# A change to a kernel

A Trainium2 kernel in raw Bass. Each change is traced through the code before it is run; then its result is given, and at the end why.

## The inputs

From the reference program:

~~~python
D_MODEL = 1024
BATCH = 1
SEQ = 256
DEPTH = 1
GRID_W = 64
CTX_LEN = 256
N_HEADS = 4
D_KEY = D_MODEL // 2
D_VAL = D_MODEL
HEAD_K = D_KEY // N_HEADS
HEAD_V = D_VAL // N_HEADS
DECAY_RANK = 16
DECAY_TAU = 16.0
CHUNK = 64
D_CONV = D_MODEL
CONV_W = 3
D_FF = ((-(-8 * D_MODEL // 3)) + 255) // 256 * 256
EPS = 1e-6
IN_SPLITS = (D_KEY, D_KEY, D_VAL, D_VAL, 2 * DECAY_RANK, D_CONV, D_CONV, D_CONV, D_MODEL, D_MODEL)
N_IN = sum(IN_SPLITS)
Q_BLOCK = 128
D_FF_2 = 2816
FFN_RES_WEIGHT = 0.5
ADA_SUBLAYERS = 3
ADA_WIDTH = ADA_SUBLAYERS * 3 * D_MODEL
MLA_HEADS = 8
MLA_Q_RANK = 256
MLA_KV_RANK = 128
MLA_NOPE = 64
MLA_ROPE = 32
MLA_V = 64
ROPE_THETA = 10000.0
CA_HEADS = 8
CA_HEAD_DIM = 64
CA_LEFT_CHUNKS = 8
CA_BAND = CA_LEFT_CHUNKS + 1
MAX_REL_DIST = 256
CA_WIDTH = CA_HEADS * CA_HEAD_DIM
MLA_OUT_WIDTH = MLA_HEADS * MLA_V
W_IN_COLS = MLA_Q_RANK + MLA_KV_RANK + MLA_ROPE + 3 * CA_WIDTH + 2 * D_MODEL
NEG_INF = -1e30
_drawn_inputs = setup_inputs
def setup_inputs(seed=0):
    out = dict(first_inputs(seed))
    for name, value in second_inputs(seed + 1).items():
        if name != "x":
            out[name + "_2"] = value
    return out
def setup_inputs(seed=0):
    import zlib
    import numpy as np
    out = dict(_drawn_inputs(seed))
    spreads = {}
    factors = {'ctx': 2.909,
     'c_ctx': 4.092,
     'b_ada': 4.261,
     'g_mix': 6.292,
     'w_dec_up': 3.168,
     'b_dec': 38.377,
     'g_head': 64.0,
     'g_ffn': 29.118,
     'g_final': 2.794,
     'mla_q_norm_2': 8.0,
     'mla_kv_norm_2': 3.252,
     'rel_bias_2': 4.617,
     'ffn2_norm_2': 3.999}
    for name, (base, spread) in spreads.items():
        noise = np.random.default_rng([zlib.crc32(name.encode()), seed]).standard_normal(out[name].shape)
        drawn = base * np.exp(spread * noise) if base else spread * noise
        out[name] = __import__('jax').numpy.asarray(drawn.astype(out[name].dtype))
    for name, factor in factors.items():
        out[name] = (out[name] * factor).astype(out[name].dtype)
    return out
~~~

## The kernel

This version passes the check below. Parts that the changes do not touch are left out, as marked.

~~~python
import math
from contextlib import ExitStack
import concourse.bass as bass
from concourse import mybir
F32 = mybir.dt.float32
F32R = mybir.dt.float32r
U32 = mybir.dt.uint32
I32 = mybir.dt.int32
ALU = mybir.AluOpType
ACT = mybir.ActivationFunctionType
AX = mybir.AxisListType
P = 128
D = 1024
T = 256
TT = T // P
KD = D // P
EPS = 1e-6
H1, HK, HV = 4, 128, 256
RANK = 16
# ... lines 20 to 24 left out
NOPE, ROPE, VD = 64, 32, 64
HR = ROPE // 2
QH = NOPE + ROPE
NEG = -1e30
QR, KVR = 256, 128
UC = 256
RING = 3
# ... lines 32 to 49 left out
    banks, held, before = [], {}, []
    for n, (kind, m) in enumerate(plan):
        if n == 0:
            b = [0]
        elif kind in DUAL:
            b = [4, 7] if n % 2 == 0 else [5, 6]
        elif kind in ("uq", "ukv"):
            b = [0, 1, 2, 3]
        elif kind in ("bra", "brb"):
# ... lines 59 to 71 left out
    for kind, _ in plan:
        if kind in DVE_EVACS:
# ... lines 74 to 92 left out
NADA1, NADAF, NADA2 = 16, 10, 12
# ... lines 94 to 102 left out
GATE_UNITS = [0, 12, 24, 36, 48]
NORM_UNITS = {2: (4, 8), 3: (16, 20), 4: (28, 32), 5: (40, 44)}
VEC = {"g_mix": 0, "g_ffn": 8, "ffn1_norm_2": 16, "mix_norm_2": 24, "ffn2_norm_2": 32,
       "b_dec": 40, "w_conv": 48, "mla_q_norm_2": 72, "mla_kv_norm_2": 74}
NVEC = 75
PARTIAL = {2: 0, 5: 2}
BROWS = 48 + 72
ADA2_STEP = [1, 3, 5, 7]
def build(nc, a, out):
    with ExitStack() as ctx:
        def sb(name, shape, dt=F32):
            return ctx.enter_context(nc.sbuf_tensor(name, shape, dt))
        def sem(name):
            return ctx.enter_context(nc.semaphore(name))
        X = sb("X", [P, TT, D])
        raw = [sb(f"raw{i}", [P, KD * UC]) for i in range(RING)]
        whi = [sb(f"whi{i}", [P, KD * UC], F32R) for i in range(RING)]
        wlo = [sb(f"wlo{i}", [P, KD * UC], F32R) for i in range(RING)]
        ada_raw = sb("ada_raw", [P, KD, UC])
# ... lines 122 to 125 left out
        KB = 256
        arena = sb("arena", [P, 87 * KB])
        ones = sb("ones", [P, P])
        twin = [ctx.enter_context(nc.psum_tensor(f"twin{i}", [P, 2, 512], F32)) for i in range(4)]
        bank = [twin[i // 2][:, i % 2, :] for i in range(8)]
        def at(kb, words):
            return arena[:, int(kb * KB):int(kb * KB) + words]
        def at3(kb, *shape):
            n = math.prod(shape)
            v = at(kb, n)
            if len(shape) == 2:
                return v.rearrange("p (a b) -> p a b", a=shape[0])
            if len(shape) == 3:
                return v.rearrange("p (a b c) -> p a b c", a=shape[0], b=shape[1])
            return v
        ident = at(85, P)
# ... lines 142 to 149 left out
        vec = cols(80)
        bcol = cols(BROWS)
        c3 = cols(KD, 3)
        shift = cols(2, KD)
        scale = cols(2, KD)
# ... lines 155 to 159 left out
        one = cols(1)
# ... lines 161 to 165 left out
        acc = at(0, 20 * UC)
        GR = at(20, D)
        ada0 = [at3(8 * j, KD, UC) for j in range(8)]
        ctxX = at3(64, TT, D)
# ... lines 170 to 176 stand in the diff
        sigb = at3(32, KD, T)
        qT1 = at3(40, H1, T)
        kT1 = at3(44, H1, T)
        siga = at3(40, KD, T)
        kTc = at3(48, H1, T)
        Eb = [at(52 + 2 * g, 512) for g in range(4)]
        Lb = [at(60 + 2 * g, 512) for g in range(4)]
# ... lines 184 to 186 left out
        scT = [at3(68 + 2 * x, TT, 2, P) for x in range(2)]
        later_S = [[at(kb, 512) for kb in kbs] for kbs in ((32, 34, 36), (38, 8, 10))]
        Mc, Ml = [at(81, 512), at(68, 512)], [at(83, 512), at(70, 512)]
        Xr = at3(52, TT, D)
        msk64 = at(72, 512)
# ... lines 192 to 198 stand in the diff
        cbS = [Xf[:, 0:512], at(77, 512)]
        ccS = [Xf[:, 512:1024], at(79, 512)]
        uS, yS = Xf[:, 1024:1536], Xf[:, 1536:2048]
        finrow = [at(52, D), at(56, D)]
        start_h = [[at(8 * q + 2 * s, 512).rearrange("p (k t) -> p k t", k=2) for q in range(4)] for s in range(2)]
# ... lines 204 to 222 left out
        U = at(72, 2048)
# ... lines 224 to 241 left out
        landed = [sem(f"landed{i}") for i in range(RING)]
        hi_ready = sem("hi_ready")
        lo_ready = sem("lo_ready")
        unit_used = sem("unit_used")
        act_evac = sem("act_evac")
# ... lines 247 to 259 left out
        dec_in = sem("dec_in")
        xr_in = sem("xr_in")
        u_in = sem("u_in")
# ... lines 263 to 269 stand in the diff
        vec_done = sem("vec_done")
        as_mm = sem("as_mm")
# ... lines 272 to 279 left out
        h_done = sem("h_done")
        h_dve = sem("h_dve")
        hhi_done = sem("hhi_done")
        hlo_done = sem("hlo_done")
        zd_mm = sem("zd_mm")
        z_abs = sem("z_abs")
        z_log = sem("z_log")
        z_min = sem("z_min")
# ... lines 288 to 290 left out
        eq_done = sem("eq_done")
        ek_done = sem("ek_done")
        ktc_tr = sem("ktc_tr")
# ... lines 294 to 368 left out
        def ring(u):
            return u % RING
# ... lines 371 to 422 left out
        def _(sp):
            def load_unit(u, kind, n):
# ... lines 425 to 431 stand in the diff
                sp.dma_start(ada_raw[:], ada_source(n)).then_inc(ada_landed, 16)
            def load_ffn(f):
# ... lines 434 to 437 left out
                def load(u, i, src, k):
                    sp.wait_ge(lo_ready, lin(3, i, u - RING + 1))
                    sp.dma_start(raw[ring(u)][:].rearrange("p (k w) -> p k w", k=k), src)\
                        .then_inc(landed[ring(u)], 16)
# ... lines 442 to 445 left out
                def step(i, m):
# ... lines 447 to 449 left out
                    if f < 2:
# ... lines 451 to 457 left out
                        sp.dma_start(ada_raw[:], w[:, :, piece(UC, i, c0 - UC * m, UC)]).then_inc(ada_landed, 16)
# ... lines 459 to 465 left out
            for s, name in enumerate(("c", "c_ctx", "c_2")):
                src = a[name] if name == "c_ctx" else a[name].rearrange("o n -> (o n)")
                sp.dma_start(craw[:, s, :], src.rearrange("(p k) -> p k", k=KD)).then_inc(c_in, 16)
            def load_start(j):
# ... lines 470 to 475 stand in the diff
                n = math.prod(v.shape) // P
                src = bass.AP(tensor=v.tensor, offset=0, ap=[[P, n], [1, P]])
                sp.dma_start(vrows[r0:r0 + n, :], src).then_inc(vec_in, 16)
# ... lines 479 to 490 stand in the diff
                    load_unit(u, kind, n)
                if (kind, n) == ("gla_out", 0):
# ... lines 493 to 515 left out
            sp.wait_ge(stored, 64)
        def hidden_part(v, m):
# ... lines 518 to 525 stand in the diff
            return 2 * n + q + 1 if q < 2 else 2 * q + n + 1
# ... lines 527 to 544 left out
        def gla_pass(g):
            d, p = divmod(g, 2)
            return d, p, [c if d == 0 else NC - 1 - c for c in range(NC)]
        def middle_and_last(d):
            return (CH // 2 - 1, CH - 1) if d == 0 else (CH // 2, 0)
        def state(g, n):
            return Eb[g] if n == 0 else later_S[g % 2][n - 1]
        def kv_order(g, n):
# ... lines 553 to 558 stand in the diff
        def _(pool):
            n_chain = [0]
            def link(ins):
                n_chain[0] += 1
                ins.then_inc(pool_chain, 1)
                pool.wait_ge(pool_chain, n_chain[0])
# ... lines 565 to 613 left out
            def load_ada(n):
                if n:
# ... lines 616 to 621 stand in the diff
                dst = acc[:, UC * ada_pos(n):UC * ada_pos(n) + UC]
                pool.wait_ge(*ada_landing(n))
                v = ada_raw
                link(nc.gpsimd.tensor_tensor(v[:], v[:], c3[:, :, s:s + 1].to_broadcast([P, KD, UC]), ALU.mult))
# ... lines 626 to 631 stand in the diff
                                    pattern=[[-1, P]], channel_multiplier=1).then_inc(ident_done, 1)
# ... lines 633 to 644 left out
            link(nc.gpsimd.affine_select(out=causal[1][:, 0:CH], in_=causal[1][:, 0:CH], compare_op=ALU.is_ge,
# ... lines 646 to 657 stand in the diff
            for t in range(TT):
                pool.wait_ge(osq_done, t + 1)
                root(orstd[:, 4 * t:4 * t + 4], oss[:, 4 * t:4 * t + 4], HV).then_inc(orstd_done, 1)
            for n in range(8, NADA1):
                adapt(n)
                if n + 1 < NADA1:
                    load_ada(n + 1)
                if n == 8:
                    pool.wait_ge(on_done, 8)
                    gate_bias(0)
            split_norm(2)
            gate_bias(1)
# ... lines 670 to 677 left out
            for j, w in ((0, QR), (1, KVR)):
                pool.wait_ge(act_evac, EV2[j][1])
# ... lines 680 to 689 left out
        def _(act):
            n_chain = [0]
            def link(ins):
                n_chain[0] += 1
                ins.then_inc(act_chain, 1)
# ... lines 695 to 707 stand in the diff
                    if n < 2:
                        act.wait_ge(x_in[n], 16)
                        run(wlo[1 + n][:, D * t:D * t + D], (ctxX if n == 0 else X)[:, t, :], ACT.Square,
# ... lines 711 to 732 left out
            def modulate(n):
                h, (hi, lo) = HF, norm_dest(n)
                act.wait_ge(as_done, n - 1)
                def affine(k, o):
                    return run(o[:, k, :], bank[norm_bank(n, k // 2)][:, k % 2 * T:k % 2 * T + T], ACT.Identity,
                               bias=shift[:, 0, k:k + 1], scale=scale[:, 0, k:k + 1])
# ... lines 739 to 746 left out
            def start_quarter(q):
                h, ks = start_h[1][q], slice(2 * q, 2 * q + 2)
                act.wait_ge(start_mod, q + 1)
                act.wait_ge(tr_done, start_turned(0, q))
                for m in range(2):
                    k = 2 * q + m
                    ins = run(h[:, m, :], bank[norm_bank(0, q)][:, T * m:T * m + T], ACT.Identity,
                              bias=shift[:, 1, k:k + 1], scale=scale[:, 1, k:k + 1])
                ins.then_inc(h_done, 1)
                act.wait_ge(h_done, q + 1)
                run(B_hi[:, ks, :], h).then_inc(hhi_done, 1)
                act.wait_ge(h_dve, q + 1)
                run(A_hi[:, ks, :], start_h[0][q]).then_inc(hhi_done, 1)
# ... lines 760 to 762 left out
            def evac1(u):
                kind, n = P1[u]
                eng, count = EV1[u]
                b = BANKS1[u]
                act.wait_ge(unit_used, u + 1)
# ... lines 768 to 774 stand in the diff
                elif kind == "v":
                    run(v_l[:, :, UC * n:UC * n + UC], b3[0])
                    run(v_c[:, :, UC * n:UC * n + UC], b3[1]).then_inc(act_evac, 1)
                elif kind == "q":
                    run(qT1[:, two, :], b3[0], scale=float(HK) ** -0.5).then_inc(act_evac, 1)
                elif kind in ("cb", "cc"):
                    if n >= 2:
                        act.wait_ge(v_done, n - 1)
                    run((cbS if kind == "cb" else ccS)[n % 2], bank[b[0]][:]).then_inc(act_evac, 1)
                elif kind == "conv_out":
                    run(yT[:, two, :], b3[0]).then_inc(act_evac, 1)
# ... lines 786 to 789 left out
                elif kind in ("ga", "gb"):
                    run((siga if kind == "ga" else sigb)[:, two, :], b3[0], ACT.Sigmoid).then_inc(act_evac, 1)
# ... lines 792 to 798 left out
            def conv_tap(n):
                act.wait_ge(dve_evac, EV1[P1.index(("ch", n))][1])
                for m in range(2):
# ... lines 802 to 816 stand in the diff
                    ins = run(v, v, ACT.Exp, scale=-1.0)
                link(ins)
                for v in (Eb[g], Lb[g], Eb[g + 1], Lb[g + 1]):
                    run(v, v, ACT.Ln, bias=1.0).then_inc(z_log, 1)
            def decays(g):
                d = g // 2
                act.wait_ge(scan_done, g + 1)
                R, E = pair3(Mc[g % 2]), pair3(Eb[g])
                lo, hi = slice(0, T - 1), slice(1, T)
                run(E[:, :, lo] if d == 0 else E[:, :, hi], R[:, :, hi] if d == 0 else R[:, :, lo], ACT.Exp,
                    scale=1.0 / 16).then_inc(ex_done, 1)
# ... lines 828 to 834 left out
            def ctx_key_tokens(g):
                act.wait_ge(ktc_tr, g + 1)
                run(Eb[g], bank[g][:]).then_inc(ktc_sb, 1)
            def scale_state(g, n):
                d, p, order = gla_pass(g)
# ... lines 840 to 842 left out
                for h in range(2):
                    v = S[:, HV * h:HV * h + HV]
                    ins = run(v, v, scale=alpha[:, g, h, c:c + 1])
                ins.then_inc(s_scaled, 1)
# ... lines 847 to 859 stand in the diff
                    decays(3)
# ... lines 861 to 908 left out
            def second():
# ... lines 910 to 953 left out
                for n2 in range(N2):
# ... lines 955 to 970 left out
                    for half in range(2):
# ... lines 972 to 977 left out
                        if slot is not None and slot < NJ:
                            j = slot
                            kind, t, heads = JOBS[j]
                            K = P * (t + 1)
# ... lines 982 to 996 left out
                    if P2[n2] in (("bra", 0), ("bra", 1)):
                        v = (siga2, sigb2)[P2[n2][1]]
                        act.wait_ge(act_evac, EV2[n2 - 1][1] if n2 == P2.index(("bra", 0)) else EV2[n2 - 2][1])
# ... lines 1000 to 1005 left out
            def merge_high(kk, m):
                g = 2 * kk + m
                act.wait_ge(ot_tr, g + 1)
                k = 4 * kk + 2 * m
# ... lines 1010 to 1029 stand in the diff
                    split(u + 2)
                gla_front(u)
# ... lines 1032 to 1059 left out
        def _(pe):
            def mm(o, l, r, start, stop, **kw):
                return nc.tensor.matmul(o, l, r, start=start, stop=stop, **kw)
            def three(o, w, x, stat_w, first, last, **kw):
                (wh, wl), (xh, xl) = w, x
                for j, (p, q) in enumerate(((wh, xh), (wh, xl), (wl, xh))):
                    l, r = (p, q) if stat_w else (q, p)
                    ins = mm(o, l, r, first and j == 0, last and j == 2, **kw)
                return ins
# ... lines 1069 to 1111 left out
            def gate(r):
                g0 = GATE_UNITS[r]
# ... lines 1114 to 1119 left out
            def shift_and_scale(n, b):
                pe.wait_ge(*ada_done(NORM_UNITS[n][1] + 3))
                for x in range(2):
                    for k in range(KD):
                        c = UC * ada_pos(NORM_UNITS[n][x]) + P * k
                        ins = mm(bank[b][:, KD * x + k:KD * x + k + 1], acc[:, c:c + P], one, True, True)
                ins.then_inc(as_mm, 1)
            def wait_banks(u, before, ev):
# ... lines 1128 to 1147 stand in the diff
                    for h in range(2):
                        c = P * (2 * t + h)
                        ins = nc.tensor.transpose(bank[g][:, c:c + P], src[:, h, P * t:P * t + P], ident)
                ins.then_inc(done, 1)
            def ctx_state(g):
                d, p, order = gla_pass(g)
# ... lines 1154 to 1162 left out
            def chunk_state(g, n):
                d, p, order = gla_pass(g)
# ... lines 1165 to 1179 left out
            def scores(g):
# ... lines 1181 to 1184 left out
                for h in range(2):
                    for c in range(NC):
                        for x in range(2):
                            js = CH * c + CH // 2 * x
                            i0, ni = (CH * c, CH) if x == d else (js, CH // 2)
                            r0, c0 = js % P, P * (2 * (c // 2) + h) + i0 % P
# ... lines 1191 to 1193 left out
            def inside_chunks(g):
                d, p, order = gla_pass(g)
# ... lines 1196 to 1201 left out
            def between_chunks(g):
                d, p, order = gla_pass(g)
                q3 = pair3(Qb[g])
                pe.wait_ge(s_scaled, kv_order(g, 2))
                for t in range(TT):
                    for h in range(2):
                        for c in (2 * t, 2 * t + 1):
                            S = state(g, order.index(c))
                            off = CH * (c % 2)
                            ins = mm(bank[2 * t + p][off:off + CH, HV * h:HV * h + HV],
                                     q3[:, h, CH * c:CH * c + CH], S[:, HV * h:HV * h + HV], False, True,
                                     skip_group_check=True)
                ins.then_inc(ox_mm, 1)
# ... lines 1215 to 1224 stand in the diff
                        turn_keys(g, Eb[g], ktc_tr)
                if (u, half) == (U_V + 3, 1):
                    for g in range(4):
                        pe.wait_ge(ktc_sb, g + 1)
                        turn_keys(g, Lb[g], kt_tr)
                slot = 2 * (u - U_Q) + half
                if slot in (0, 1):
                    pe.wait_ge(act_evac, EV1[U_Q - 1][1])
# ... lines 1233 to 1315 left out
            def second():
                def job(slot):
                    if slot < NJ:
                        kind, t, heads = JOBS[slot]
                        K = P * (t + 1)
# ... lines 1321 to 1421 left out
            def after_half(n2, half, job, out_group):
# ... lines 1423 to 1452 left out
                if slot is not None:
                    if slot == 0:
                        pe.wait_ge(qk_sb, 8)
                        pe.wait_ge(act_evac, EV2[P2.index(("ukv", 0))][1])
# ... lines 1457 to 1474 stand in the diff
                    pe.wait_ge(xn_done, 2 * n + t + 1)
                    for q in quarters:
                        if q >= 2:
                            pe.wait_ge((h_done, h_dve)[n], q - 1)
                        for m in range(2):
                            k = 2 * q + m
                            c = T * m + P * t
                            ins = nc.tensor.transpose(bank[norm_bank(n, q)][:, c:c + P], src[:, t, P * k:P * k + P],
# ... lines 1483 to 1499 stand in the diff
                if q == 0:
                    pe.wait_ge(lo_ready, 2)
# ... lines 1502 to 1507 stand in the diff
                                               k == 0 and half == 0, None, False)
# ... lines 1509 to 1540 stand in the diff
                if u < 2:
                    continue
# ... lines 1543 to 1545 left out
                pe.wait_ge(lo_ready, u + 1)
# ... lines 1547 to 1549 left out
                if kind in first and n == 0:
                    first_product(u, bank[b[0]], x, 2, kind in TOKEN_MAJOR, *first[kind]).then_inc(unit_used, 1)
# ... lines 1552 to 1582 left out
        def _(dve):
            n_chain = [0]
            def link(ins):
                n_chain[0] += 1
                ins.then_inc(dve_chain, 1)
                dve.wait_ge(dve_chain, n_chain[0])
            def tt(o, x, y, op):
                return nc.vector.tensor_tensor(o, x, y, op)
            def ts(o, x, s1, s2, op0, op1=ALU.bypass):
                if s2 is None:
                    return nc.vector.tensor_scalar(o, x, s1, None, op0)
                return nc.vector.tensor_scalar(o, x, s1, s2, op0, op1)
            def stt(o, x, sc, y, op0, op1):
# ... lines 1596 to 1606 stand in the diff
                dve.wait_ge(arrived, lin(16, i, count))
# ... lines 1608 to 1628 left out
            def norm(n):
                src, dst = (ctxX if n == 0 else xg if n == 3 else X), norm_source(n)
                for t in range(TT):
# ... lines 1632 to 1647 stand in the diff
            def start_quarter(q):
                ks = slice(2 * q, 2 * q + 2)
                start_columns(q)
                dve.wait_ge(start_mod, q + 1)
                dve.wait_ge(tr_done, start_turned(1, q))
                for m in range(2):
                    k = 2 * q + m
                    ins = ts(start_h[0][q][:, m, :], bank[norm_bank(1, q)][:, T * m:T * m + T],
                             scale[:, 0, k:k + 1], shift[:, 0, k:k + 1], ALU.mult, ALU.add)
                ins.then_inc(h_dve, 1)
                for s, (hi, lo) in ((1, (B_hi, B_lo)), (0, (A_hi, A_lo))):
                    dve.wait_ge(hhi_done, 2 * q + (1 if s else 2))
                    rest(lo[:, ks, :], start_h[s][q], hi[:, ks, :]).then_inc(hlo_done, 2)
# ... lines 1661 to 1758 left out
            def last_residual(u, b, old):
# ... lines 1760 to 1762 left out
                dve.wait_ge(x_part, 2 if old is Xr else 5)
                for t in range(TT):
                    if t == 0:
                        dve.wait_ge(half_out, 1 if old is Xr else 2)
                    else:
                        dve.wait_ge(unit_used, u + 1)
                    ins = tt(T3[:, t, :], bank[1 if t else b][:, 0:UC], GR[:, cs], ALU.mult)
                    if t:
                        ins.then_inc(dve_evac, 1)
                        dve.wait_ge(dve_evac, EV1[u][1] if old is Xr else EV2[u - BASE_P2][1])
# ... lines 1773 to 1795 stand in the diff
                for h in range(2):
# ... lines 1797 to 1799 left out
                    else:
                        ins = nc.vector.tensor_tensor_scan(R3[:, h, :], ones256, E3[:, h, :], 0.0,
# ... lines 1802 to 1808 stand in the diff
                    link(nc.vector.tensor_tensor_scan(L, msk64, M, 0.0, ALU.mult, ALU.add))
                else:
                    link(nc.vector.tensor_tensor_scan(L[:, ::-1], msk64, M[:, ::-1], 0.0, ALU.mult, ALU.add))
# ... lines 1812 to 1832 left out
            def first_state(g):
                d, p, order = gla_pass(g)
# ... lines 1835 to 1858 left out
                    .then_inc(sc_ready, 1)
# ... lines 1860 to 1871 stand in the diff
                    for g in range(4):
# ... lines 1873 to 1968 left out
            def second():
# ... lines 1970 to 2074 left out
                for n2 in range(N2):
# ... lines 2076 to 2108 left out
                        adapt(n, 0, acc[:, UC * ada_pos(n):UC * ada_pos(n) + UC], ADA[n][0])
                    if P2[n2] == ("out2", 0):
# ... lines 2111 to 2126 stand in the diff
                gla_step(2 * (u - 1 - U_Q) + 1)
                if u:
                    split(u + 2)
# ... lines 2130 to 2188 left out
~~~

## The check

Each version is built for the chip and then run in the instruction-level simulator with its race detector on. The run must end, and the outputs must be finite and agree with the reference within bounds. A version can fail by a data race, a semaphore race, a deadlock, NaN or inf, wrong values, a read of memory that it has not written, or a refusal by the build. The simulator fills memory that was never written with NaN and refuses most reads of bytes that still belong to an earlier tile.

## Change 1, to the kernel above

~~~diff
--- before.py
+++ after.py
@@ -170,7 +170,11 @@
         craw = at3(81, 3, KD)
         vrows = at(82, P)
         brows = at(82.5, P)
-        ddT = arena[0:2 * RANK, 20 * KB:22 * KB].rearrange("p (s t) -> p s t", s=2)
+        dd_out = at(20, P)
+        ada_flat = ada_raw[:, :, :].rearrange("p k n -> p (k n)")
+        c_wide = ada_flat[:, 0:KD * 32].rearrange("p (k s) -> p k s", k=KD)
+        start_rows = [ada_flat[:, 256 + P * q:384 + P * q] for q in range(4)]
+        dd_w = ada_flat[:, 768:768 + KD * P].rearrange("p (k w) -> p k w", k=KD)
         v_l = at3(24, TT, D)
         on = v_l
         v_c = at3(32, TT, D)
@@ -192,7 +196,7 @@
         ones256 = at(74, 256)
         causal = [at(75, P), at(75.5, P)]
         ghb = at(76, HV)
-        wdec = arena[0:2 * RANK, 77 * KB:81 * KB].rearrange("p (d n) -> p d n", d=2)
+        wdec = at3(77, 2, 512)
         T0, T1 = at(81, 512), at(83, 512)
         yT = X[:, :, :].rearrange("p t d -> p (t d)").rearrange("p (k t) -> p k t", k=KD)
         Xf = X[:, :, :].rearrange("p t d -> p (t d)")
@@ -263,7 +267,10 @@
         pos_in = sem("pos_in")
         gr_in = sem("gr_in")
         ident_done = sem("ident_done")
+        start_mm = sem("start_mm")
+        start_row = sem("start_row")
         start_cols = sem("start_cols")
+        c_zero = sem("c_zero")
         start_mod = sem("start_mod")
         consts = sem("consts")
         vec_tr = sem("vec_tr")
@@ -425,7 +432,7 @@
                 src, k, w = unit_source(kind, n)
                 if u >= RING:
                     sp.wait_ge(lo_ready, u - RING + 1)
-                dst = raw[ring(u)][:, 0:k * w].rearrange("p (k w) -> p k w", k=k)
+                dst = dd_w if kind == "dd" else raw[ring(u)][:, 0:k * w].rearrange("p (k w) -> p k w", k=k)
                 sp.dma_start(dst, src).then_inc(landed[ring(u)], 16)
             def load_ada(n):
                 sp.wait_ge(*ada_done(n - 1))
@@ -470,6 +477,7 @@
                 sp.dma_start(ada0[j], a["w_ada"][0].rearrange("(p k) n -> p k n", k=KD)[:, :, UC * j:UC * j + UC])\
                     .then_inc(start_ada[j], 16)
             load_start(0)
+            load_start(4)
             sp.dma_start(ctxX, a["ctx"].rearrange(tok, p=P)).then_inc(x_in[0], 16)
             for name, r0 in VEC.items():
                 v = a[name]
@@ -479,12 +487,10 @@
             for name, r0, n in (("b_ada", 0, 48), ("b_ada_2", 48, 72)):
                 src = bass.AP(tensor=a[name].tensor, offset=0, ap=[[P, n], [1, P]])
                 sp.dma_start(brows[r0:r0 + n, :], src).then_inc(vec_in, 16)
-            load_start(4)
             sp.dma_start(X[:], a["x"].rearrange(tok, p=P)).then_inc(x_in[1], 16)
-            load_start(1)
             load_unit(0, *P1[0])
             load_unit(1, *P1[1])
-            for j in (5, 2, 6, 3, 7):
+            for j in (1, 5, 2, 6, 3, 7):
                 load_start(j)
             for u, (kind, n) in enumerate(P1):
                 if u >= 2:
@@ -518,8 +524,6 @@
             return v[:, 2 * (m % 3):2 * (m % 3) + 2, :].rearrange("p a b -> p (a b)")
         def norm_source(n):
             return ctxX if n == 0 else X[:] if n == 1 else XN
-        def dd_part(v):
-            return v[:, 0:KD * P].rearrange("p (k w) -> p k w", k=KD)[:, :, 0:2 * RANK]
         def norm_dest(n):
             return (B_hi, B_lo) if n == 0 else (A_hi, A_lo)
         def start_turned(n, q):
@@ -553,6 +557,11 @@
             return 6 * (g // 2) + 2 * n + g % 2 + 1
         def q_order(g):
             return 2 * (g % 2) + g // 2 + 1
+        def token_halves(v):
+            return v.rearrange("p (t c) -> p t c", t=2)
+        def decay_part(g, s, h):
+            o = T * (g % 2) + P * h
+            return twin[s][:, :, o:o + P]
         def pair3(v):
             return v.rearrange("p (h t) -> p h t", h=2)
         @block.gpsimd
@@ -616,6 +625,7 @@
                     pool.wait_ge(*ada_done(n - 1))
                 else:
                     pool.wait_ge(start_cols, 4)
+                    pool.wait_ge(unit_used, 1)
                 pool.dma_start(ada_raw[:], ada_source(n)).then_inc(ada_landed_p, 16)
             def adapt(n):
                 s = 0 if ADA[n][0] == 0 else 2
@@ -626,6 +636,7 @@
                 link(nc.gpsimd.tensor_tensor(v[:, 0:4, :], v[:, 0:4, :], v[:, 4:8, :], ALU.add))
                 link(nc.gpsimd.tensor_tensor(v[:, 0:2, :], v[:, 0:2, :], v[:, 2:4, :], ALU.add))
                 nc.gpsimd.tensor_tensor(dst, v[:, 0, :], v[:, 1, :], ALU.add).then_inc(ada_sum, 1)
+            nc.gpsimd.memset(ada_flat[:, 0:KD * 32], 0.0).then_inc(c_zero, 1)
             nc.gpsimd.memset(mhalf, -0.5)
             link(nc.gpsimd.memset(ident, 0.0))
             nc.gpsimd.affine_select(out=ident, in_=ident, compare_op=ALU.not_equal, fill=1.0, base=0,
@@ -646,12 +657,14 @@
                                          fill=0.0, base=CH - 1, pattern=[[0, CH]], channel_multiplier=-1))
             nc.gpsimd.memset(msk64.rearrange("p (c j) -> p c j", j=CH)[:, :, 0:1], 0.0).then_inc(consts, 1)
             pool.dma_start(ghb, a["g_head"][0].partition_broadcast(P)).then_inc(gh_in, 16)
-            for d in range(2):
-                pool.dma_start(wdec[RANK * d:RANK * d + RANK, d, :], a["w_dec_up"][0, d]).then_inc(dec_in, 16)
+            for i in range(4):
+                for d in range(2):
+                    r0 = 2 * RANK * i + RANK * d
+                    pool.dma_start(wdec[r0:r0 + RANK, d, :], a["w_dec_up"][0, d]).then_inc(dec_in, 16)
             norm(0)
             norm(1)
             load_ada(0)
-            pool.wait_ge(hlo_done, 16)
+            pool.wait_ge(ktc_tr, 4)
             for n in range(8):
                 adapt(n)
                 load_ada(n + 1)
@@ -695,13 +708,13 @@
                 act.wait_ge(act_chain, n_chain[0])
             def run(o, i, f=ACT.Copy, **kw):
                 return nc.scalar.activation(o, i, f, **kw)
-            def split(u, i=0):
+            def split(u, i=0, count=1):
                 if isinstance(i, int) and u + 3 * i >= UNITS:
                     return
                 act.wait_ge(landed[ring(u)], landings(u, i))
                 if not isinstance(i, int) or u + 3 * i >= RING:
                     act.wait_ge(unit_used, lin(3, i, u - RING + 1))
-                run(whi[ring(u)][:], raw[ring(u)][:]).then_inc(hi_ready, 1)
+                run(whi[ring(u)][:], raw[ring(u)][:]).then_inc(hi_ready, count)
             def squares(n):
                 for t in range(TT):
                     c = 2 * n + t
@@ -768,7 +781,7 @@
                 two = slice(2 * n, 2 * n + 2)
                 b3 = [bank[x][:].rearrange("p (m t) -> p m t", m=2) for x in b]
                 if kind == "dd":
-                    run(ddT, b3[0][0:2 * RANK]).then_inc(act_evac, 1)
+                    run(dd_out, bank[0][:, 0:P]).then_inc(act_evac, 1)
                 elif kind == "k":
                     run(kT1[:, two, :], b3[0])
                     run(kTc[:, two, :], b3[1]).then_inc(act_evac, 1)
@@ -802,15 +815,16 @@
                     c = VEC["w_conv"] + KD + 2 * n + m
                     ins = run(yS[:, T * m:T * m + T], uS[:, T * m:T * m + T], scale=vec[:, c:c + 1])
                 ins.then_inc(tap_done, 1)
-            def log_decays(g):
-                d, p, order = gla_pass(g)
-                for s, E in ((0, Eb[g]), (1, Lb[g])):
-                    act.wait_ge(zd_mm, 2 * g + s + 1)
-                    for h in range(2):
-                        col = VEC["b_dec"] + H1 * d + 2 * p + h
-                        ins = run(E[:, T * h:T * h + T], bank[2 * (g % 2) + s][:, T * h:T * h + T], ACT.Abs,
-                                  bias=vec[:, col:col + 1])
-                    ins.then_inc(z_abs, 1)
+            def log_decays(g0):
+                act.wait_ge(zd_mm, 2 * g0 + 4)
+                for s in range(2):
+                    for g in (g0, g0 + 1):
+                        d, p, order = gla_pass(g)
+                        E = pair3(Eb[g] if s == 0 else Lb[g])
+                        for h in range(2):
+                            col = VEC["b_dec"] + H1 * d + 2 * p + h
+                            ins = run(token_halves(E[:, h, :]), decay_part(g, s, h), ACT.Abs, bias=vec[:, col:col + 1])
+                        ins.then_inc(z_abs, 1)
             def soft_part(g):
                 act.wait_ge(z_abs, 2 * g + 4)
                 for v in (Eb[g], Lb[g], Eb[g + 1], Lb[g + 1]):
@@ -847,13 +861,11 @@
             def gla_front(u):
                 if u == U_K:
                     log_decays(0)
-                    log_decays(1)
                     soft_part(0)
                 if u == U_K + 1:
                     decays(0)
                     decays(1)
                     log_decays(2)
-                    log_decays(3)
                     soft_part(2)
                 if u == U_V:
                     decays(2)
@@ -1010,20 +1022,20 @@
                 b = bank[6] if kk == 0 else bank[m]
                 run(B_hi[:, k:k + 2, :], b[:].rearrange("p (m t) -> p m t", m=2)).then_inc(ohi_done, 1)
             act.wait_ge(c_in, 48)
+            act.wait_ge(c_zero, 1)
+            run(c_wide[:, :, 0:2].rearrange("p k s -> p s k"), craw[:, 0:2, :], ACT.Silu)
             run(c3.rearrange("p k s -> p s k"), craw, ACT.Silu).then_inc(c_silu, 1)
             act.wait_ge(vec_tr, 1)
             run(vec[:, 0:NVEC], bank[6][:, 0:NVEC])
             run(bcol, bank[6][:, P:P + BROWS]).then_inc(vec_done, 1)
             squares(0)
             squares(1)
-            act.wait_ge(landed[0], 16)
-            run(dd_part(whi[0]), dd_part(raw[0])).then_inc(hi_ready, 1)
             start_quarter(0)
-            split(1)
+            split(1, count=2)
             start_quarter(1)
             start_quarter(2)
+            start_quarter(3)
             split(2)
-            start_quarter(3)
             for u in range(N1):
                 if u:
                     evac1(u - 1)
@@ -1128,20 +1140,21 @@
                 for v in before:
                     eng, count = ev[v]
                     pe.wait_ge(evac_sem[eng], count)
-            def decay_products(g):
-                d, p, order = gla_pass(g)
-                if g == 0:
-                    pe.wait_ge(dec_in, 32)
+            def decay_products(g0):
+                if g0 == 0:
+                    pe.wait_ge(dec_in, 128)
                     pe.wait_ge(consts, 1)
                     pe.wait_ge(act_evac, EV1[0][1])
-                if g >= 2:
-                    pe.wait_ge(z_min, 2 * (g - 2) + 2)
-                for s in range(2):
+                else:
+                    pe.wait_ge(z_min, 2 * g0)
+                for g in (g0, g0 + 1):
+                    d, p, order = gla_pass(g)
                     for h in range(2):
-                        c = HK * (2 * p + h)
-                        ins = mm(bank[2 * (g % 2) + s][:, T * h:T * h + T], wdec[:, d, c:c + HK], ddT[:, 1 - s, :],
-                                 True, True)
-                    ins.then_inc(zd_mm, 1)
+                        for i in range(4):
+                            r, c = slice(32 * i, 32 * i + 32), HK * (2 * p + h)
+                            o = T * (g % 2) + P * h
+                            ins = mm(bank[i][:, o:o + P], wdec[r, d, c:c + HK], dd_out[r, :], True, True)
+                ins.then_inc(zd_mm, 4)
             def turn_keys(g, src, done):
                 src = pair3(src)
                 for t in range(TT):
@@ -1215,10 +1228,8 @@
             def gla(u, half):
                 if (u, half) == (U_K, 0):
                     decay_products(0)
-                    decay_products(1)
                 if (u, half) == (U_K + 1, 0):
                     decay_products(2)
-                    decay_products(3)
                 if (u, half) == (U_V + 3, 0):
                     pe.wait_ge(ek_done, 4)
                     for g in range(4):
@@ -1457,18 +1468,20 @@
                     job(slot)
                     if slot in (13, 14):
                         out_group(0, slot - 13)
-            def start_columns(j):
-                x, q = divmod(j, 4)
-                if q and x == 0:
+            def start_modulation(q):
+                if q:
                     pe.wait_ge(start_mod, q)
-                pe.wait_ge(start_ada[j], 16)
-                for m in range(2):
-                    c = 2 * (KD * x + 2 * q + m)
-                    for k in range(KD):
-                        ins = mm(bank[3][:, c:c + 2], ada0[j][:, k, P * m:P * m + P], c3[:, k, 0:2],
-                                 k == 0, k == KD - 1)
-                if x:
-                    ins.then_inc(start_cols, 1)
+                pe.wait_ge(start_ada[q], 16)
+                pe.wait_ge(start_ada[4 + q], 16)
+                for k in range(KD):
+                    for i in range(4):
+                        x, m = divmod(i, 2)
+                        ins = mm(bank[3][32 * i:32 * i + 32, 0:P], c_wide[:, k, :],
+                                 ada0[4 * x + q][:, k, P * m:P * m + P], k == 0, k == KD - 1)
+                ins.then_inc(start_mm, 1)
+            def turn_rows(q):
+                pe.wait_ge(start_row, q + 1)
+                nc.tensor.transpose(bank[3][:, T:T + P], start_rows[q], ident).then_inc(start_cols, 1)
             def start_turn(n, *quarters):
                 src = norm_source(n)
                 for t in range(TT):
@@ -1483,17 +1496,18 @@
                                                       ident)
                         if t == TT - 1:
                             ins.then_inc(tr_done, 1)
-            def decay_part(q):
-                wh, wl = dd_part(whi[0]), dd_part(wlo[0])
+            def decay_quarter(q):
                 if q == 0:
-                    pe.wait_ge(lo_ready, 1)
+                    pe.wait_ge(landed[0], 16)
                     pe.wait_ge(vec_done, 1)
-                for s, x in ((1, B), (0, A)):
-                    pe.wait_ge(hlo_done, 4 * q + (2 if s else 4))
-                    for k in (2 * q, 2 * q + 1):
-                        ins = three(bank[0][0:2 * RANK, T * s:T * s + T], (wh[:, k, :], wl[:, k, :]),
-                                    (x[0][:, k, :], x[1][:, k, :]), True, k == 0 and s == 1, k == KD - 1,
-                                    skip_group_check=True)
+                pe.wait_ge(h_done, q + 1)
+                pe.wait_ge(h_dve, q + 1)
+                for m in range(2):
+                    k = 2 * q + m
+                    for i in range(4):
+                        x, th = 1 - i // 2, i % 2
+                        ins = mm(bank[0][32 * i:32 * i + 32, 0:P], dd_w[:, k, 0:2 * RANK],
+                                 start_h[x][q][:, m, P * th:P * th + P], k == 0, k == KD - 1)
                 if q == 3:
                     ins.then_inc(unit_used, 1)
             def key_part(q):
@@ -1502,6 +1516,7 @@
                     pe.wait_ge(vec_done, 1)
                 b = BANKS1[1]
                 for x, o in ((B, bank[b[1]]), (A, bank[b[0]])):
+                    pe.wait_ge(hlo_done, 4 * q + (2 if x is B else 4))
                     for half in range(2):
                         for k in (2 * q, 2 * q + 1):
                             ins = step_product(1, o[:, T * half:T * half + T], x, half, False, k,
@@ -1509,32 +1524,32 @@
                 if q == 3:
                     ins.then_inc(unit_used, 1)
             pe.wait_ge(c_silu, 1)
-            start_columns(0)
+            start_modulation(0)
             pe.wait_ge(ident_done, 1)
             pe.wait_ge(vec_in, 16 * (len(VEC) + 2))
             nc.tensor.transpose(bank[6][:, 0:NVEC], vrows[0:NVEC, :], ident[0:NVEC, 0:NVEC])
             nc.tensor.transpose(bank[6][:, P:P + BROWS], brows[0:BROWS, :], ident[0:BROWS, 0:BROWS])\
                 .then_inc(vec_tr, 1)
-            start_columns(4)
+            turn_rows(0)
             start_turn(0, 0, 1)
-            start_columns(1)
             start_turn(1, 0, 1)
-            decay_part(0)
-            start_columns(5)
+            start_modulation(1)
+            decay_quarter(0)
+            turn_rows(1)
             key_part(0)
-            start_columns(2)
             start_turn(0, 2)
             start_turn(1, 2)
-            decay_part(1)
-            start_columns(6)
+            start_modulation(2)
+            decay_quarter(1)
+            turn_rows(2)
             key_part(1)
-            start_columns(3)
             start_turn(0, 3)
             start_turn(1, 3)
-            start_columns(7)
-            decay_part(2)
+            start_modulation(3)
+            decay_quarter(2)
+            turn_rows(3)
             key_part(2)
-            decay_part(3)
+            decay_quarter(3)
             key_part(3)
             gla(U_K, 0)
             for u, (kind, n) in enumerate(P1):
@@ -1596,11 +1611,11 @@
                 return nc.vector.scalar_tensor_tensor(out=o, in0=x, scalar=sc, in1=y, op0=op0, op1=op1)
             def rest(o, x, hi):
                 return tt(o, x, hi.bitcast(F32), ALU.subtract)
-            def split(u, i=0):
+            def split(u, i=0, count=1):
                 if isinstance(i, int) and u + 3 * i >= UNITS:
                     return
                 dve.wait_ge(hi_ready, lin(3, i, u + 1))
-                rest(wlo[ring(u)][:], raw[ring(u)][:], whi[ring(u)][:]).then_inc(lo_ready, 1)
+                rest(wlo[ring(u)][:], raw[ring(u)][:], whi[ring(u)][:]).then_inc(lo_ready, count)
             def adapt(n, i, dst, blk):
                 s = 0 if blk == 0 else 2
                 arrived, count = ada_landing(n)
@@ -1632,16 +1647,21 @@
                     c = 2 * n + t
                     dve.wait_ge(rstd_done, c + 1)
                     ts(dst[:, t, :], src[:, t, :], rstd[:, c:c + 1], None, ALU.mult).then_inc(xn_done, 1)
+            def start_copy(q):
+                dve.wait_ge(start_mm, q + 1)
+                nc.vector.tensor_copy(start_rows[q], bank[3][:, 0:P]).then_inc(start_row, 1)
             def start_columns(q):
                 k = slice(2 * q, 2 * q + 2)
-                v = bank[3][:, 0:32].rearrange("p (x k s) -> p x s k", x=2, s=2)
+                v = bank[3][:, T:T + P].rearrange("p (x k s) -> p x s k", x=2, k=2)[:, :, 0:2, :]
                 both = [P, 2, 2]
+                if q:
+                    start_copy(q)
                 dve.wait_ge(start_cols, q + 1)
                 if q == 0:
                     dve.wait_ge(vec_done, 1)
-                tt(shift[:, :, k], v[:, 0, :, k], bcol[:, 2 * q:2 * q + 2].unsqueeze(1).to_broadcast(both), ALU.add)
+                tt(shift[:, :, k], v[:, 0], bcol[:, 2 * q:2 * q + 2].unsqueeze(1).to_broadcast(both), ALU.add)
                 c = KD + 2 * q
-                link(tt(scale[:, :, k], v[:, 1, :, k], bcol[:, c:c + 2].unsqueeze(1).to_broadcast(both), ALU.add))
+                link(tt(scale[:, :, k], v[:, 1], bcol[:, c:c + 2].unsqueeze(1).to_broadcast(both), ALU.add))
                 g = VEC["g_mix"] + 2 * q
                 stt(scale[:, :, k], scale[:, :, k], 1.0, vec[:, g:g + 2].unsqueeze(1).to_broadcast(both),
                     ALU.add, ALU.mult).then_inc(start_mod, 1)
@@ -1773,23 +1793,25 @@
                     else:
                         link(ins)
                     tt(X[:, t, cs], old[:, t, cs], T3[:, t, :], ALU.add).then_inc(x_ready, 1)
-            def log_decays(g):
-                d, p, order = gla_pass(g)
-                if g >= 2:
-                    dve.wait_ge(eq_done, g - 1)
-                for s, M in ((0, Mc[g % 2]), (1, Ml[g % 2])):
-                    dve.wait_ge(z_abs, 2 * g + s + 1)
-                    for h in range(2):
-                        col = VEC["b_dec"] + H1 * d + 2 * p + h
-                        ins = ts(M[:, T * h:T * h + T], bank[2 * (g % 2) + s][:, T * h:T * h + T],
-                                 vec[:, col:col + 1], 0.0, ALU.add, ALU.min)
-                    ins.then_inc(z_min, 1)
+            def log_decays(g0):
+                for s in range(2):
+                    dve.wait_ge(z_abs, 2 * g0 + 2 * s + 2)
+                    for g in (g0, g0 + 1):
+                        d, p, order = gla_pass(g)
+                        if g >= 2 and s == 0:
+                            dve.wait_ge(eq_done, g - 1)
+                        M = pair3(Mc[g % 2] if s == 0 else Ml[g % 2])
+                        for h in range(2):
+                            col = VEC["b_dec"] + H1 * d + 2 * p + h
+                            ins = ts(token_halves(M[:, h, :]), decay_part(g, s, h), vec[:, col:col + 1], 0.0,
+                                     ALU.add, ALU.min)
+                        ins.then_inc(z_min, 1)
             def sums(g):
                 d = g // 2
                 M, E = Mc[g % 2], Eb[g]
                 if g == 0:
                     dve.wait_ge(consts, 1)
-                dve.wait_ge(z_min, 2 * g + 1)
+                dve.wait_ge(z_min, 4 * (g // 2) + g % 2 + 1)
                 dve.wait_ge(z_log, 2 * g + 1)
                 link(tt(E, M, E, ALU.subtract))
                 E3, R3 = pair3(E), pair3(M)
@@ -1802,7 +1824,7 @@
                                                            ALU.mult, ALU.add)
                 ins.then_inc(scan_done, 1)
                 M, L = Ml[g % 2], Lb[g]
-                dve.wait_ge(z_min, 2 * g + 2)
+                dve.wait_ge(z_min, 4 * (g // 2) + g % 2 + 3)
                 dve.wait_ge(z_log, 2 * g + 2)
                 link(tt(M, M, L, ALU.subtract))
                 if d == 0:
@@ -1860,12 +1882,10 @@
             def gla_front(u):
                 if u == U_K:
                     log_decays(0)
-                    log_decays(1)
                     sums(0)
                     sums(1)
                 if u == U_K + 1:
                     log_decays(2)
-                    log_decays(3)
                     sums(2)
                     sums(3)
                 if u == U_V:
@@ -2111,16 +2131,15 @@
                         gate_row(3)
                         dve.wait_ge(gr_done, 4)
                 evac2(N2 - 1)
+            start_copy(0)
             norm(0)
             norm(1)
-            dve.wait_ge(hi_ready, 1)
-            rest(dd_part(wlo[0]), dd_part(raw[0]), dd_part(whi[0])).then_inc(lo_ready, 1)
             start_quarter(0)
-            split(1)
+            split(1, count=2)
             start_quarter(1)
             start_quarter(2)
+            start_quarter(3)
             split(2)
-            start_quarter(3)
             for u in range(N1):
                 if u:
                     evac1(u - 1)
~~~

### Trace

1. Inventory, in diff order.
- Names: `ddT` becomes `dd_out = at(20, P)`. `ada_raw` (2048 words) gains `c_wide` 0–255, `start_rows` 256–767 and `dd_w` 768–1791. `wdec` now spans 128 partitions.
- Semaphores added: `start_mm`, `start_row`, `c_zero`.
- SP: unit `dd` lands in `dd_w`, still incrementing `landed[0]`. Start loads are reordered.
- Helpers: `dd_part` goes; `token_halves` and `decay_part` come.
- Pool: `load_ada(0)` also waits `unit_used` 1. Memset of `c_wide`. Eight `dec_in` DMAs. The first `adapt` waits `ktc_tr` 4 in place of `hlo_done` 16.
- ACT: `split(count)`, `dd` evacuation, paired `log_decays`, a `c_wide` Silu. The `landed[0]` wait and the `dd` split are removed.
- PE: paired `decay_products`, `start_modulation`, `turn_rows`, `decay_quarter`; `key_part` gains `hlo_done` waits; a new issue order.
- DVE: `start_copy`, a new view in `start_columns`, paired `log_decays`, new `z_min` counts, `dd` split removed, `split(1, count=2)`.

2. Space in `ada_raw`. `c_wide` is 8·32 = 256 words. `start_rows[3]` is 640–767. `dd_w` ends at 1792, below 2048. The removed `dd_part` viewed the `dd` unit as 8 × 128, which matches `dd_w`'s shape. The pieces are disjoint.

3. `c_wide` contents. Columns 2..31 of each k come from the memset, and ACT waits `c_zero` 1 before writing columns 0 and 1. PE waits `c_silu`, which sits on the later Silu on the same ACT queue, and that queue is FIFO. No NaN enters the 32-wide stationary operand.

4. `start_modulation(q)`. For i = 0..3, output `bank[3][32*i:32*i+32, 0:P]` starts at partition 0, 32, 64 or 96, all legal column tiles. Each quadrant has its own start at k = 0, and the Trainium skill's PSUM page gives zero regions per bank × quadrant, so the four interleaved groups do not clear each other. Every row of the bank's 128 columns is written before `start_copy`.

5. Bank 3 between PE and DVE. PE: `start_mm` q+1. DVE copies, then `start_row` q+1. PE transposes into columns 256–383, then `start_cols` q+1. DVE reads, then `start_mod` q+1, and `start_modulation(q+1)` waits for that. For q = 0 the copy precedes `norm(0)`, so `turn_rows(0)` is not behind `xn_done`. For q = 3 the chain ends at `start_mod` 4. No collision and no cycle here.

6. Index check. Transposed column 32i + s with i = 2x + m matches `rearrange("p (x k s) -> p x s k", x=2, k=2)[:, :, 0:2, :]`. `v[:, 0]` is [P, s=2, k=2], the shape of `shift[:, :, k]`.

7. `decay_quarter`. i = 0, 1 give x = 1 (context) with token halves 0, 1; i = 2, 3 give x = 0. The h tiles are guarded by `h_done` and `h_dve` q+1. `start_h` spans start at 8q + 2s, each two units long; `dd_out` at 20 is clear of them.

8. `decay_products`. Row tile i writes only `bank[i]`, so different row tiles never share a bank. For g0 = 0, offsets are 0, 128, 256, 384. `decay_part` with s = 0 reads banks 0 and 1, the context, as `ddT[:, 1 - s, :]` did. `dec_in` 128 equals eight DMAs × 16. The other 16 rows of each `wdec` group need zeros; any memset of `wdec` is in lines left out, so that point stays open.

9. Counts. `zd_mm` reaches 4 then 8; ACT waits 4 and 8. `z_abs` is waited at 2, 4, 6, 8 by DVE. `z_min` order is (s0,g0), (s0,g1), (s1,g0), (s1,g1): `sums(0)` waits 1, 3; `sums(1)` 2, 4; `sums(2)` 5, 7; `sums(3)` 6, 8. All match. Banks are reused at `z_min` 4, after ACT and DVE both read.

10. Reuse of bank 3 and `ada_raw`. `decay_products(0)` follows `decay_quarter(3)`, which required `h_done` 4 and hence `start_mod` 4. `load_ada(0)` waits `start_cols` 4 (the last read of `c_wide` and the rows) and `unit_used` 1 (the last read of `dd_w`). Covered.

11. `ktc_tr` 4 for the first `adapt`: PE has by then passed `key_part(3)`, hence `hlo_done` 16, so `start_h` is dead. Does anything before `U_V + 3` need `ada_sum`? The printed front units show none; gate positions are partly hidden.

12. Removed waits. The old ACT lines had `act.wait_ge(landed[0], 16)`, then `hi_ready` 1, then DVE `lo_ready` 1. SP's unit 3, also ring slot 0, waits `lo_ready, u - RING + 1` = 1. Formerly that proved the `dd` load had landed before unit 3's DMA was issued.

13. Now `lo_ready` jumps 0 → 2 at DVE `split(1, count=2)`. Does that imply `landed[0]` reached 16? DVE's split waits `hi_ready` 2. ACT's split waits `landed[1]` 16. ACT and DVE `start_quarter(0)` wait `start_mod` 1, `tr_done` and their mutual counts. PE supplies those from `turn_rows(0)` and `start_turn(0/1, 0, 1)`, all issued before `decay_quarter(0)`. The only new waiter is `pe.wait_ge(landed[0], 16)` inside `decay_quarter(0)`, later on PE. Nothing in the chain to `lo_ready` passes through it.

14. Consequence. SP can issue unit 3's DMA with `.then_inc(landed[0], 16)` while the `dd` DMA is unfinished, or before PE has passed its wait for 16. Does SP queue order help? The Trainium skill's DMA page says completion is not FIFO per issuing engine, and that two DMAs in flight on one semaphore can satisfy a wait early by mixing increments. So the 16 can be met by unit 3's increments while `dd_w` is partly unlanded. The printed SP loop has only the `lo_ready` wait before unit 3.

15. Other slots. Unit 4 uses `landed[1]` and waits `lo_ready` 2, behind ACT's `landed[1]` 16. Unit 5 waits `lo_ready` 3, behind `landed[2]` 16. Only slot 0 lost its ordering. ACT's wait for unit 3 needs 32, the sum of both loads, and is sound.

16. Weighing. Arithmetic, banks and counts hold. The fault is the wait on `landed[0]` ≥ 16, unordered with unit 3's increment of the same semaphore. It is structural, so a race detector can flag it even when timing is benign; the possible early read of `dd_w` is its consequence. The forecast is a semaphore race, with some doubt over whether the detector treats SP's DMAs as ordered.

Verdict before the run: it fails with a semaphore race (chance of passing: 24 in 100).

### Result

The version passed the check. It also gave the right result on a Trainium2 chip.

## Why change 1 passed

A near version failed with a data race:

~~~text
PsumBankConflict: PSUM bank conflict (core 0): PE WRITE(twin1) and the earlier PE WRITE(twin1) both use PSUM bank 2, partitions 0-31, and nothing orders them: the earlier instruction is PE instruction #296 and engine PE is only synchronized with PE instructions through #270. PSUM collision: two Tensor Engine matmuls from different row tiles (stationary operands at SBUF partitions 32 and 0, tiling mode 32x128) write the same PSUM bank quadrant (partitions 0-127 and 0-127) without ordering. The PE array runs different row tiles of one tiling mode concurrently; on trn2 this is NRT error 1004 (PSUM_COLLISION) at 4 or more fp32 columns per matmul and silently wrong sums at 1-2 columns.
[cut]
~~~

From that version to this one (the hunks that bear on the fault; 11 others are left out):

~~~diff
--- before.py
+++ after.py
@@ -558,4 +558,9 @@
         def q_order(g):
             return 2 * (g % 2) + g // 2 + 1
+        def token_halves(v):
+            return v.rearrange("p (t c) -> p t c", t=2)
+        def decay_part(g, s, h):
+            o = T * (g % 2) + P * h
+            return twin[s][:, :, o:o + P]
         def pair3(v):
             return v.rearrange("p (h t) -> p h t", h=2)
@@ -811,13 +816,14 @@
                     ins = run(yS[:, T * m:T * m + T], uS[:, T * m:T * m + T], scale=vec[:, c:c + 1])
                 ins.then_inc(tap_done, 1)
-            def log_decays(g):
-                d, p, order = gla_pass(g)
-                for s, E in ((0, Eb[g]), (1, Lb[g])):
-                    act.wait_ge(zd_mm, 2 * g + s + 1)
-                    for h in range(2):
-                        col = VEC["b_dec"] + H1 * d + 2 * p + h
-                        ins = run(E[:, T * h:T * h + T], bank[2 * (g % 2) + s][:, T * h:T * h + T], ACT.Abs,
-                                  bias=vec[:, col:col + 1])
-                    ins.then_inc(z_abs, 1)
+            def log_decays(g0):
+                act.wait_ge(zd_mm, 2 * g0 + 4)
+                for s in range(2):
+                    for g in (g0, g0 + 1):
+                        d, p, order = gla_pass(g)
+                        E = pair3(Eb[g] if s == 0 else Lb[g])
+                        for h in range(2):
+                            col = VEC["b_dec"] + H1 * d + 2 * p + h
+                            ins = run(token_halves(E[:, h, :]), decay_part(g, s, h), ACT.Abs, bias=vec[:, col:col + 1])
+                        ins.then_inc(z_abs, 1)
             def soft_part(g):
                 act.wait_ge(z_abs, 2 * g + 4)
@@ -1144,14 +1148,11 @@
                 else:
                     pe.wait_ge(z_min, 2 * g0)
-                for h in range(2):
-                    for turn in range(2):
-                        for s in range(2):
-                            for th in range(2):
-                                g = g0 + (th + turn) % 2
-                                d, p, order = gla_pass(g)
-                                r = slice(32 * (2 * s + th), 32 * (2 * s + th) + 32)
-                                c, o = HK * (2 * p + h), T * h + P * th
-                                ins = mm(bank[2 * (g % 2) + s][:, o:o + P], wdec[r, d, c:c + HK], dd_out[r, :],
-                                         True, True)
+                for g in (g0, g0 + 1):
+                    d, p, order = gla_pass(g)
+                    for h in range(2):
+                        for i in range(4):
+                            r, c = slice(32 * i, 32 * i + 32), HK * (2 * p + h)
+                            o = T * (g % 2) + P * h
+                            ins = mm(bank[i][:, o:o + P], wdec[r, d, c:c + HK], dd_out[r, :], True, True)
                 ins.then_inc(zd_mm, 4)
             def turn_keys(g, src, done):
@@ -1793,15 +1794,17 @@
                         link(ins)
                     tt(X[:, t, cs], old[:, t, cs], T3[:, t, :], ALU.add).then_inc(x_ready, 1)
-            def log_decays(g):
-                d, p, order = gla_pass(g)
-                if g >= 2:
-                    dve.wait_ge(eq_done, g - 1)
-                for s, M in ((0, Mc[g % 2]), (1, Ml[g % 2])):
-                    dve.wait_ge(z_abs, 2 * g + s + 1)
-                    for h in range(2):
-                        col = VEC["b_dec"] + H1 * d + 2 * p + h
-                        ins = ts(M[:, T * h:T * h + T], bank[2 * (g % 2) + s][:, T * h:T * h + T],
-                                 vec[:, col:col + 1], 0.0, ALU.add, ALU.min)
-                    ins.then_inc(z_min, 1)
+            def log_decays(g0):
+                for s in range(2):
+                    dve.wait_ge(z_abs, 2 * g0 + 2 * s + 2)
+                    for g in (g0, g0 + 1):
+                        d, p, order = gla_pass(g)
+                        if g >= 2 and s == 0:
+                            dve.wait_ge(eq_done, g - 1)
+                        M = pair3(Mc[g % 2] if s == 0 else Ml[g % 2])
+                        for h in range(2):
+                            col = VEC["b_dec"] + H1 * d + 2 * p + h
+                            ins = ts(token_halves(M[:, h, :]), decay_part(g, s, h), vec[:, col:col + 1], 0.0,
+                                     ALU.add, ALU.min)
+                        ins.then_inc(z_min, 1)
             def sums(g):
                 d = g // 2
~~~

The easiest place to break is `decay_products`, where four row tiles run from `r = slice(32 * i, 32 * i + 32)`. `ins = mm(bank[i][:, o:o + P], ...)` gives each row tile its own bank: 0, 32, 64 and 96 write banks 0, 1, 2 and 3 only.

The near version wrote `bank[2 * (g % 2) + s]` from row slice `2 * s + th`. Bank 2 (g odd, s = 0) got row tile 32 at `turn` 0 and row tile 0 at `turn` 1. Those are the partitions, bank and PE–PE pair in the message. Disjoint columns did not help, and PE queue order is not enough between different row tiles of one tiling mode that write the same bank quadrant. The message states this rule, and so does the Trainium skill's PSUM page.

The readers follow the new layout. With i = 2s + th, `twin[s][:, :, o:o + P]` reads banks 2s and 2s + 1 as token halves 0 and 1. `act.wait_ge(zd_mm, 2 * g0 + 4)` waits for the whole pair, because both g now share all four banks. The second pair waits for `z_min` 4.

The early wait on `landed[0]` is likely closed by ACT's wait for `landed[1]` in `split(1, count=2)`, which precedes `lo_ready` 2 and so unit 3's DMA.

The trace in hindsight. Step 14 went wrong: "the 16 can be met by unit 3's increments while `dd_w` is partly unlanded". It cited the warnings that completion is not FIFO per issuing engine and that two DMAs in flight can mix increments on one semaphore. The Trainium skill's DMA page also says that each engine's semaphore increment lands only after all earlier writes from that engine; its counterexample is a later k = 1 DMA after a k = 16 one.

SP issues `load_unit(0, *P1[0])` before `load_unit(1, *P1[1])`, both into 128-partition tiles, so k = 16 is likely; the source shapes are not printed. Then `landed[1]` at 16 implies `landed[0]` at 16. Step 13 named that wait but did not draw the consequence. Step 15's "Only slot 0 lost its ordering" and step 16's forecast of a semaphore race rest on the same error, and the check reported no such race. A chip run that settles this ordering in general: not run; the one reported chip result was right.

Step 11 was incomplete. `hlo_done` 16 does not cover `decay_quarter`, which also reads `start_h`; `ktc_tr` 4 does, being issued later on PE, whose matmuls complete in program order.

Step 8 had the row-tile rule right.

To carry over. When a removed wait seems to leave a DMA semaphore unordered, check whether a later full-width DMA from the same queue, already waited for, covers the earlier one engine by engine. When matmuls are packed into row tiles, check that no two row tiles write one bank quadrant unordered.
